# A change to a kernel

A Trainium2 kernel in Tile. Each change is traced through the code before it is run; then its result is given, and at the end why.

## The inputs

From the reference program:

~~~python
D_MODEL = 2048
BATCH = 1
SEQ = 512
DEPTH = 1
CTX_LEN = 256
GRID_W = 64
N_HEADS = 8
N_KV_HEADS = 2
HEAD_DIM = 128
GROUP = N_HEADS // N_KV_HEADS
ATTN_WIDTH = N_HEADS * HEAD_DIM
KV_WIDTH = N_KV_HEADS * HEAD_DIM
CONV_WIDTH = D_MODEL - ATTN_WIDTH
CONV_GROUPS = 16
CONV_K = 3
IN_WIDTH = ATTN_WIDTH + 2 * KV_WIDTH + 3 * CONV_WIDTH
D_FF = 5632
ROPE_THETA = 10000.0
ROPE_AXIS_DIM = HEAD_DIM // 2
Q_BLOCK = 128
EPS = 1e-6
N_MOD = 6
kernel_name = "hybrid_gqa_shortconv_convffn_dit"
_drawn_inputs = setup_inputs
def setup_inputs(seed: int = 0) -> dict:
    key = jax.random.key(seed)
    ks = jax.random.split(key, 20)
    f32 = jnp.float32
    nrm = lambda k, s, sc: jax.random.normal(k, s, f32) * sc
    return {
        "x": nrm(ks[0], (BATCH, SEQ, D_MODEL), 1.0),
        "c": nrm(ks[1], (BATCH, D_MODEL), 1.0),
        "ctx": nrm(ks[2], (BATCH, CTX_LEN, D_MODEL), 1.0),
        "c_ctx": nrm(ks[3], (D_MODEL,), 1.0),
        "w_ada": nrm(ks[4], (DEPTH, D_MODEL, N_MOD * D_MODEL), 0.5 * D_MODEL ** -0.5),
        "b_ada": nrm(ks[5], (DEPTH, N_MOD * D_MODEL), 0.01),
        "norm1_w": 1.0 + nrm(ks[6], (DEPTH, D_MODEL), 0.02),
        "w_in": nrm(ks[7], (DEPTH, D_MODEL, IN_WIDTH), D_MODEL ** -0.5),
        "q_norm_w": 1.0 + nrm(ks[8], (DEPTH, HEAD_DIM), 0.02),
        "k_norm_w": 1.0 + nrm(ks[9], (DEPTH, HEAD_DIM), 0.02),
        "conv_w": nrm(ks[10], (DEPTH, CONV_K, CONV_WIDTH), CONV_K ** -0.5),
        "attn_out_norm_w": 1.0 + nrm(ks[11], (DEPTH, ATTN_WIDTH), 0.02),
        "conv_out_norm_w": 1.0 + nrm(ks[12], (DEPTH, CONV_WIDTH), 0.02),
        "w_o": nrm(ks[13], (DEPTH, D_MODEL, D_MODEL), D_MODEL ** -0.5),
        "norm2_w": 1.0 + nrm(ks[14], (DEPTH, D_MODEL), 0.02),
        "w_ffn_up": nrm(ks[15], (DEPTH, D_MODEL, 2 * D_FF), D_MODEL ** -0.5),
        "ffn_conv_w": nrm(ks[16], (DEPTH, CONV_K, 2 * D_FF), CONV_K ** -0.5),
        "w_ffn_down": nrm(ks[17], (DEPTH, D_FF, D_MODEL), D_FF ** -0.5),
        "final_norm_w": 1.0 + nrm(ks[18], (D_MODEL,), 0.02),
    }
def setup_inputs(seed=0):
    import zlib
    import numpy as np
    out = dict(_drawn_inputs(seed))
    spreads = {}
    factors = {'b_ada': 3.565,
     'norm1_w': 7.475,
     'q_norm_w': 8.0,
     'k_norm_w': 8.0,
     'attn_out_norm_w': 8.0,
     'conv_out_norm_w': 8.0,
     'norm2_w': 8.0,
     'final_norm_w': 2.844}
    for name, (base, spread) in spreads.items():
        noise = np.random.default_rng([zlib.crc32(name.encode()), seed]).standard_normal(out[name].shape)
        drawn = base * np.exp(spread * noise) if base else spread * noise
        out[name] = __import__('jax').numpy.asarray(drawn.astype(out[name].dtype))
    for name, factor in factors.items():
        out[name] = (out[name] * factor).astype(out[name].dtype)
    return out
~~~

## The kernel

This version passes the check below.

~~~python
import math
from contextlib import ExitStack
import numpy as np
import concourse.bass as bass
import concourse.tile as tile
from concourse import mybir
from concourse._compat import with_exitstack
F32 = mybir.dt.float32
F32R = mybir.dt.float32r
AF = mybir.ActivationFunctionType
ALU = mybir.AluOpType
MUL, ADD, SUB, POW = ALU.mult, ALU.add, ALU.subtract, ALU.pow
P = 128
D = 2048
KT = D // P
T = 512
NT = T // P
C = 256
S = T + C
H = 8
HKV = 2
GRID_W = 64
DFF = 5632
FT = DFF // P
CH = 4
EPS = 1e-6
THETA = 10000.0
COLS = [
    ("b_ada", 96), ("norm1_w", 16), ("norm2_w", 16), ("final_norm_w", 16),
    ("q_norm_w", 1), ("k_norm_w", 1), ("attn_out_norm_w", 8), ("conv_out_norm_w", 8),
    ("conv_w", 24), ("ffn_conv_w", 264),
]
COFF = {}
_o = 0
for _n, _w in COLS:
    COFF[_n] = _o
    _o += _w
NCOL = _o
def r(ap):
    return ap.bitcast(F32R)
@with_exitstack
def tile_hybrid_block(ctx: ExitStack, tc: tile.TileContext, a: dict, out: bass.AP):
    nc = tc.nc
    pe, act, dve, pool, sp = nc.tensor, nc.scalar, nc.vector, nc.gpsimd, nc.sync
    PS = bass.MemoryType.PSUM
    cp = ctx.enter_context(tc.tile_pool(name="cp", bufs=1))
    sm = ctx.enter_context(tc.tile_pool(name="sm", bufs=4))
    wp = ctx.enter_context(tc.tile_pool(name="wp", bufs=3))
    hx = ctx.enter_context(tc.tile_pool(name="hx", bufs=40))
    tp = ctx.enter_context(tc.tile_pool(name="tp", bufs=7))
    dp = ctx.enter_context(tc.tile_pool(name="dp", bufs=1, space=bass.MemoryType.DRAM))
    def big(name):
        return hx.tile([P, T], F32, tag="hx", name=name)
    def tmp(name, n=T):
        return tp.tile([P, T], F32, tag="t", name=name)[:, :n]
    cols = cp.tile([P, NCOL], F32, name="cols")
    sp.dma_start(out=cols, in_=a["cols"])
    ident = cp.tile([P, P], F32, name="ident")
    sp.dma_start(out=ident, in_=a["ident"])
    def col(name, i):
        o = COFF[name] + i
        return cols[:, o:o + 1]
    ones = cp.tile([P, P], F32, name="ones")
    dve.memset(ones, 1.0)
    half = cp.tile([P, 8], F32, name="half")
    dve.memset(half, -0.5)
    sel = cp.tile([P, H, H], F32, name="sel")
    dve.memset(sel, 0.0)
    for h in range(H):
        dve.memset(sel[:, h, h:h + 1], 1.0)
    mod = cp.tile([P, 96], F32, name="mod")
    modc = cp.tile([P, 32], F32, name="modc")
    sil = cp.tile([P, D], F32, name="sil")
    rstd_c = cp.tile([P, T], F32, name="rstd_c")
    accs = cp.tile([P, T], F32, name="accs")
    kraw = [cp.tile([P, T], F32, name=f"kraw{i}") for i in range(HKV)]
    cacc, rcx = kraw[0][:, :C], kraw[0][:, C:]
    acca, rstd_a = kraw
    xp = dp.tile([P, KT, T], F32, name="xp")
    yd = dp.tile([P, 8, T], F32, name="yd")
    warm = sm.tile([P, 8], F32, tag="warm", name="warm", bufs=1)
    pool.tensor_tensor(out=warm, in0=ones[:, :8], in1=half, op=POW)
    def split_w(wr, n, eng=None):
        wh = wp.tile([P, 1024], F32, tag="wh", name="wh")
        wl = wp.tile([P, 1024], F32, tag="wl", name="wl")
        act.copy(r(wh[:, :n]), wr[:, :n])
        (eng or dve).tensor_tensor(out=r(wl[:, :n]), in0=wr[:, :n], in1=wh[:, :n], op=SUB)
        return wh, wl
    behind = [None]
    def fetch_w(dst, src):
        behind[0] = sp.dma_start(out=dst, in_=src).ins.name
    def fetch(dst, src):
        i = sp.dma_start(out=dst, in_=src).ins
        if behind[0] is not None:
            tc.add_manual_dep(i, behind[0], mybir.DependencyInfo(
                mybir.DependencyClass.NoSync, mybir.DependencyReason.DATA), reason="pace")
    def load_w(src, n, eng=None):
        wr = wp.tile([P, 1024], F32, tag="wr", name="wr", bufs=4)
        fetch_w(wr[:, :n], src)
        return split_w(wr, n, eng)
    def mm3(ps, wh, wl, xh, xl, start, stop):
        pe.matmul(ps, r(wh), r(xh), start=start, stop=False)
        pe.matmul(ps, r(wh), r(xl), start=False, stop=False)
        pe.matmul(ps, r(wl), r(xh), start=False, stop=stop)
    def matvec(src, s, dst, tile_, eng=None, add=None):
        acc = sm.tile([P, 2], F32, tag="acc", name="acc")
        for i in range(2):
            wr = tile_()
            fetch(wr, src[:, 1024 * i:1024 * (i + 1)])
            si = s[:, i * 1024:(i + 1) * 1024]
            if eng is None:
                dve.tensor_tensor_reduce(out=wr, in0=wr, in1=si, op0=MUL, op1=ADD,
                                         scale=1.0, scalar=0.0, accum_out=acc[:, i:i + 1])
            else:
                eng.tensor_tensor(out=wr, in0=wr, in1=si, op=MUL)
                act.activation(wr, wr, AF.Identity, accum_out=acc[:, i:i + 1])
        if add is None:
            dve.tensor_tensor(out=dst, in0=acc[:, 0:1], in1=acc[:, 1:2], op=ADD)
        else:
            dve.scalar_tensor_tensor(out=dst, in0=acc[:, 0:1], scalar=acc[:, 1:2], in1=add,
                                     op0=ADD, op1=ADD)
    def ada(j, s, dst, tile_, eng=None):
        matvec(a["w_ada"][j], s, dst, tile_, eng, col("b_ada", j))
    def scale1(dst, w):
        dve.tensor_scalar(out=dst, in0=dst, scalar1=1.0, scalar2=w, op0=ADD, op1=MUL)
    def rstd_cols(src, n, width):
        v = sm.tile([P, 16], F32, tag="rv", name="rv")[:, :n]
        dve.tensor_scalar(out=v, in0=src, scalar1=1.0 / width, scalar2=EPS, op0=MUL, op1=ADD)
        q = sm.tile([P, 16], F32, tag="rq", name="rq")[:, :n]
        for i in range(0, n, 8):
            e = min(i + 8, n)
            pool.tensor_tensor(out=q[:, i:e], in0=v[:, i:e], in1=half[:, :e - i], op=POW)
        return q
    def spread(q, nt, psb):
        dg = tmp("dg", nt * P)
        for t in range(nt):
            dve.tensor_scalar(out=dg[:, t * P:(t + 1) * P], in0=ident, scalar1=q[:, t:t + 1],
                              scalar2=None, op0=MUL)
        pe.matmul(psb, ones, dg, start=True, stop=True)
    def rstd_bcast(acc, nt, width, psum, dst):
        ps = psum("st")
        for t in range(nt):
            pe.matmul(ps[:, 2 * t:2 * t + 2], acc[:, t * P:(t + 1) * P], ones[:, :2],
                      start=True, stop=True)
        q = rstd_cols(ps[:, 0:2 * nt:2], nt, width)
        spread(q, nt, ps[:, :nt * P])
        act.copy(dst, ps[:, :nt * P])
    def shift_split(t, bias, hi, lo):
        act.activation(r(hi), t, AF.Identity, bias=bias)
        dve.scalar_tensor_tensor(out=r(lo), in0=t, scalar=bias, in1=hi, op0=ADD, op1=SUB)
    def conv3(dst, src, w, w0, w1, w2):
        act.activation(dst, src, AF.Identity, scale=w1)
        n = w
        dve.scalar_tensor_tensor(out=dst[:, 1:n], in0=src[:, :n - 1], scalar=w0,
                                 in1=dst[:, 1:n], op0=MUL, op1=ADD)
        dve.scalar_tensor_tensor(out=dst[:, :n - 1], in0=src[:, 1:n], scalar=w2,
                                 in1=dst[:, :n - 1], op0=MUL, op1=ADD)
    def add_square(acc, src, first, n=T, eng=None):
        if first:
            act.activation(acc, src, AF.Square)
        else:
            s = tmp("sq", n)
            act.activation(s, src, AF.Square)
            (eng or pool).tensor_tensor(out=acc, in0=acc, in1=s, op=ADD)
    arx = ctx.enter_context(ExitStack())
    arp = arx.enter_context(tc.tile_pool(name="arp", bufs=3, side="right"))
    def ar_tile():
        return arp.tile([P, 1024], F32, tag="ar", name="ar")
    def wr_tile():
        return wp.tile([P, 1024], F32, tag="wr", name="wr", bufs=4)
    psx = ctx.enter_context(ExitStack())
    psA = psx.enter_context(tc.tile_pool(name="psA", bufs=8, space=PS, reuse_waits="tile"))
    def psum(name):
        return psA.tile([P, T], F32, tag="ps", name=name)
    def load_silu(dst, src):
        rows = [wr_tile() for _ in range(2)]
        for i in range(2):
            sp.dma_start(out=rows[i][0:1, :],
                         in_=src[i * 1024:(i + 1) * 1024].rearrange("(o k) -> o k", o=1))
        for j in range(4):
            ps = psum("cb")
            pe.matmul(ps, ones[0:1, :], rows[j // 2][0:1, (j % 2) * T:(j % 2 + 1) * T],
                      start=True, stop=True)
            act.activation(dst[:, j * T:(j + 1) * T], ps, AF.Silu)
    hh = [big(f"hh{k}") for k in range(KT)]
    hl = [big(f"hl{k}") for k in range(KT)]
    qraw = [None] * H
    NQ = 7
    with tc.tile_pool(name="xpl", bufs=16) as xpl:
        load_silu(sil, a["c"])
        xt = []
        acc, rx = kraw[1], rstd_c
        def sh1(k):
            ada(k, sil, mod[:, k:k + 1], ar_tile)
        g0 = [psum(f"g0_{i}") for i in range(NQ)]
        for k in range(KT):
            x = xpl.tile([P, T], F32, tag="x", name="x")
            fetch(x, a["x"][:, k])
            xt.append(x)
            sc = mod[:, 16 + k:17 + k]
            ada(16 + k, sil, sc, ar_tile)
            scale1(sc, col("norm1_w", k))
            act.activation(r(hh[k]), x, AF.Identity, scale=sc)
            dve.scalar_tensor_tensor(out=r(hl[k]), in0=x, scalar=sc, in1=hh[k], op0=MUL, op1=SUB)
            wh, wl = load_w(a["w_g0"][k], NQ * P, pool)
            add_square(acc, x, k == 0, eng=dve)
            for i in range(NQ):
                sl = slice(i * P, (i + 1) * P)
                mm3(g0[i], wh[:, sl], wl[:, sl], hh[k], hl[k], k == 0, k == KT - 1)
        sh1(0)
        rstd_bcast(acc, NT, D, psum, rx)
        for i in range(NQ):
            qraw[i] = big(f"q{i}")
            dve.tensor_tensor(out=qraw[i], in0=g0[i], in1=rx, op=MUL)
        g0 = [psum(f"g1_{i}") for i in range(7)]
        for k in range(KT):
            if k + 1 < KT:
                sh1(k + 1)
            t = tmp("hm")
            dve.scalar_tensor_tensor(out=t, in0=xt[k], scalar=mod[:, 16 + k:17 + k], in1=rx,
                                     op0=MUL, op1=MUL)
            shift_split(t, mod[:, k:k + 1], hh[k], hl[k])
            wh, wl = load_w(a["w_g1"][k], 7 * P, pool)
            for i in range(7):
                sl = slice(i * P, (i + 1) * P)
                mm3(g0[i], wh[:, sl], wl[:, sl], hh[k], hl[k], k == 0, k == KT - 1)
    ab = ctx.enter_context(ExitStack())
    kvp = ab.enter_context(tc.tile_pool(name="kvp", bufs=1, reuse_waits="tile"))
    cs = kvp.tile([P, T], F32, name="cs")
    sn = kvp.tile([P, T], F32, name="sn")
    Kh = [kvp.tile([P, S], F32, name=f"Kh{i}") for i in range(HKV)]
    Kl = [kvp.tile([P, S], F32, name=f"Kl{i}") for i in range(HKV)]
    Vh = kvp.tile([P, S // P, HKV * P], F32, name="Vh")
    Vl = kvp.tile([P, S // P, HKV * P], F32, name="Vl")
    qs = kvp.tile([P, NT, H], F32, name="qs")
    qsn = kvp.tile([P, NT, H], F32, name="qsn")
    qb = kvp.tile([P, H], F32, name="qb")
    with tc.tile_pool(name="scp", bufs=1, reuse_waits="tile") as scp:
        shb = scp.tile([P, D], F32, tag="row", name="shb")
        for j in range(4):
            ps = psum("shb")
            spread(mod[:, 4 * j:4 * j + 4], 4, ps)
            act.copy(shb[:, j * T:(j + 1) * T], ps)
        silc = scp.tile([P, D], F32, tag="row", name="silc")
        fillers = []
        def fill(n):
            for _ in range(n):
                if fillers:
                    fillers.pop(0)()
        def ctx_stat(k):
            x = tmp("cx", C)
            sp.dma_start(out=x, in_=a["ctx"][:, k])
            add_square(cacc, x, k == 0, C)
        def ada_c(j):
            ada(j, silc, modc[:, j:j + 1], ar_tile, pool if j % 2 else None)
            if j >= 16:
                scale1(modc[:, j:j + 1], col("norm1_w", j - 16))
        for i in range(NQ):
            fillers.append(lambda i=i: matvec(a["w_qt"][i], shb, qb[:, i:i + 1], ar_tile))
        fillers.append(lambda: load_silu(silc, a["c_ctx"]))
        for j in range(32):
            fillers.append(lambda j=j: ada_c(j))
            if j % 2:
                fillers.append(lambda j=j: ctx_stat(j // 2))
        for j in range(32, 38):
            fillers.append(lambda j=j: ada(j, sil, mod[:, j:j + 1], ar_tile, pool if j % 2 else None))
        def conv_group(g, pb, pc, ph):
            c = tmp("cc")
            act.copy(c, pc)
            dve.tensor_tensor(out=c, in0=c, in1=ph, op=MUL)
            u = tmp("cu")
            conv3(u, c, T, col("conv_w", g), col("conv_w", 8 + g), col("conv_w", 16 + g))
            dve.tensor_tensor(out=u, in0=u, in1=pb, op=MUL)
            add_square(accs, u, g == 0)
            sp.dma_start(out=yd[:, g], in_=u)
        def project(m):
            ps = psum("pj")
            for hf in range(2):
                wh, wl = load_w(a["w_in"][m, :, hf * 1024:(hf + 1) * 1024], 1024)
                for kk in range(8):
                    k = hf * 8 + kk
                    sl = slice(kk * P, (kk + 1) * P)
                    mm3(ps, wh[:, sl], wl[:, sl], hh[k], hl[k], k == 0, k == KT - 1)
            return ps
        def tables(w):
            sp.dma_start(out=cs, in_=a["cos"])
            sp.dma_start(out=sn, in_=a["sin"])
            act.activation(cs, cs, AF.Identity, scale=w)
            act.activation(sn, sn, AF.Identity, scale=w)
        def rope(src, dst, eng):
            t2 = tmp("r2")
            for qd in range(4):
                i0, o0 = qd * 32, (qd ^ 1) * 32
                eng.tensor_tensor(out=t2[o0:o0 + 32, :], in0=src[i0:i0 + 32, :],
                                  in1=sn[i0:i0 + 32, :], op=MUL)
            eng.tensor_tensor(out=dst, in0=src, in1=cs, op=MUL)
            eng.tensor_tensor(out=dst, in0=dst, in1=t2, op=ADD)
        def head_rows(sqs, n):
            ps = psum("hr")
            nh = len(sqs)
            for i, s in enumerate(sqs):
                pe.matmul(ps[:nh, :n], sel[:, i, :nh], s, start=i == 0, stop=i == nh - 1)
            rows = tmp("rows", n)
            act.copy(rows[:nh], ps[:nh, :n])
            pt = psum("ht")
            for t in range(n // P):
                pe.transpose(pt[:, t * nh:(t + 1) * nh], rows[:nh, t * P:(t + 1) * P],
                             ident[:nh, :nh])
            return pt
        kst = []
        def k_evac(i, ps):
            act.copy(kraw[i], ps)
            s = tmp("ksq")
            act.activation(s, ps, AF.Square)
            kst.append(s)
        def q_finish(h):
            if h >= H:
                return
            q = tmp("qf")
            if h < NQ:
                act.activation(q, qraw[h], AF.Identity, bias=qb[:, h:h + 1])
            else:
                act.copy(q, qraw[h])
            s = tmp("qsq")
            act.activation(s, q, AF.Square)
            rope(q, qraw[h], pool)
            pe.matmul(hr[:H, :], sel[:, h, :], s, start=h == 0, stop=h == H - 1)
        def k_finish():
            tables(col("k_norm_w", 0))
            pt = head_rows(kst, T)
            q = rstd_cols(pt[:, :8], 8, P)
            for i in range(HKV):
                t = tmp("kr")
                rope(kraw[i], t, pool)
                psb = psum("kb")
                spread(q[:, i:8:2], NT, psb)
                dve.tensor_tensor(out=t, in0=t, in1=psb, op=MUL)
                act.copy(r(Kh[i][:, :T]), t)
                dve.tensor_tensor(out=r(Kl[i][:, :T]), in0=t, in1=Kh[i][:, :T], op=SUB)
        k_evac(0, g0[6])
        ps = project(9)
        conv_group(0, g0[0], g0[1], g0[2])
        fill(3)
        k_evac(1, ps)
        ps = project(7)
        conv_group(1, g0[3], g0[4], g0[5])
        fill(3)
        qraw[7] = big("q7")
        act.copy(qraw[7], ps)
        k_finish()
        for g in range(2, 8):
            pc = project(20 + g)
            if g == 3:
                tables(col("q_norm_w", 0))
                hr = psum("qr")
            if g >= 3:
                q_finish(2 * g - 6)
            fill(3)
            ph = project(28 + g)
            if 3 <= g < 7:
                q_finish(2 * g - 5)
            fill(3)
            pb = project(12 + g)
            fill(3)
            conv_group(g, pb, pc, ph)
        pv = [psum(f"v{t}") for t in range(NT)]
        for ch in range(4):
            wh, wl = load_w(a["w_v"][:, ch * 1024:(ch + 1) * 1024], 1024)
            for kk in range(4):
                k = ch * 4 + kk
                sl = slice(kk * 256, (kk + 1) * 256)
                for t in range(NT):
                    ts = slice(t * P, (t + 1) * P)
                    o = pv[t][:, :256]
                    pe.matmul(o, r(hh[k][:, ts]), r(wh[:, sl]), start=k == 0, stop=False)
                    pe.matmul(o, r(hh[k][:, ts]), r(wl[:, sl]), start=False, stop=False)
                    pe.matmul(o, r(hl[k][:, ts]), r(wh[:, sl]), start=False, stop=k == KT - 1)
        def v_evac(t, ps):
            act.copy(r(Vh[:, t, :]), ps[:, :256])
            dve.tensor_tensor(out=r(Vl[:, t, :]), in0=ps[:, :256], in1=Vh[:, t, :], op=SUB)
        for t in range(NT):
            v_evac(t, pv[t])
        fill(100)
        rstd_bcast(cacc, C // P, D, psum, rcx)
        rstd_bcast(accs, NT, 1024, psum, rstd_c)
        pck = [psum(f"ck{i}") for i in range(HKV)]
        pcv = [psum(f"cv{i}") for i in range(C // P)]
        def ctx_kv(k2):
            wh, wl = load_w(a["w_kv"][k2], 1024)
            for kk in range(2):
                k = k2 * 2 + kk
                x = tmp("cx", C)
                sp.dma_start(out=x, in_=a["ctx"][:, k])
                dve.scalar_tensor_tensor(out=x, in0=x, scalar=modc[:, 16 + k:17 + k], in1=rcx,
                                         op0=MUL, op1=MUL)
                hc = tmp("hc")
                hi, lo = hc[:, :C], hc[:, C:]
                shift_split(x, modc[:, k:k + 1], hi, lo)
                for i in range(HKV):
                    sl = slice(kk * 512 + i * P, kk * 512 + (i + 1) * P)
                    mm3(pck[i][:, :C], wh[:, sl], wl[:, sl], hi, lo, k == 0, k == KT - 1)
                sl = slice(kk * 512 + 256, kk * 512 + 512)
                for t in range(C // P):
                    ts = slice(t * P, (t + 1) * P)
                    o = pcv[t][:, :256]
                    pe.matmul(o, r(hi[:, ts]), r(wh[:, sl]), start=k == 0, stop=False)
                    pe.matmul(o, r(hi[:, ts]), r(wl[:, sl]), start=False, stop=False)
                    pe.matmul(o, r(lo[:, ts]), r(wh[:, sl]), start=False, stop=k == KT - 1)
        def ctx_finish():
            for t in range(C // P):
                v_evac(NT + t, pcv[t])
            sqs = []
            for i in range(HKV):
                s = tmp("csq", C)
                act.activation(s, pck[i][:, :C], AF.Square)
                sqs.append(s)
            pt = head_rows(sqs, C)
            q = rstd_cols(pt[:, :4], 4, P)
            for i in range(HKV):
                psb = psum("kb")
                spread(q[:, i:4:2], C // P, psb[:, :C])
                kb = tmp("kbs", C)
                act.copy(kb, psb[:, :C])
                t = tmp("kct", C)
                dve.scalar_tensor_tensor(out=t, in0=pck[i][:, :C], scalar=col("k_norm_w", 0),
                                         in1=kb, op0=MUL, op1=MUL)
                act.copy(r(Kh[i][:, T:]), t)
                dve.tensor_tensor(out=r(Kl[i][:, T:]), in0=t, in1=Kh[i][:, T:], op=SUB)
        for k2 in range(KT // 2):
            ctx_kv(k2)
        ctx_finish()
        rows = tmp("rows")
        act.copy(rows[:H], hr[:H, :])
        pt = psum("qt")
        for t in range(NT):
            pe.transpose(pt[:, t * H:(t + 1) * H], rows[:H, t * P:(t + 1) * P], ident[:H, :H])
        for t in range(NT):
            q = rstd_cols(pt[:, t * H:(t + 1) * H], H, P)
            dve.tensor_scalar(out=qs[:, t, :], in0=q, scalar1=P ** -0.5, scalar2=None, op0=MUL)
            dve.tensor_scalar(out=qsn[:, t, :], in0=q, scalar1=-(P ** -0.5), scalar2=None, op0=MUL)
    psx.close()
    with tc.tile_pool(name="psS", bufs=2, space=PS, reuse_waits="tile") as psS, \
            tc.tile_pool(name="psB", bufs=1, space=PS, reuse_waits="tile") as psB, \
            tc.tile_pool(name="pp", bufs=4, reuse_waits="tile") as pp:
        def psum(name, bufs=1):
            return psB.tile([P, T], F32, tag=name, name=name, bufs=bufs)
        ch_, cl_ = [], []
        for g in range(8):
            hi, lo = big("ch"), big("cl")
            y = tmp("y")
            sp.dma_start(out=y, in_=yd[:, g])
            act.activation(r(hi), y, AF.Identity, scale=col("conv_out_norm_w", g))
            dve.scalar_tensor_tensor(out=r(lo), in0=y, scalar=col("conv_out_norm_w", g),
                                     in1=hi, op0=MUL, op1=SUB)
            ch_.append(hi)
            cl_.append(lo)
        ah, al = [], []
        units = [(h, pr) for h in range(H) for pr in range(2)]
        qhl, probs = {}, {}
        def split_q(h):
            qh, ql = tmp("qh"), tmp("ql")
            act.copy(r(qh), qraw[h])
            pool.tensor_tensor(out=r(ql), in0=qraw[h], in1=qh, op=SUB)
            qhl[h] = (qh, ql)
        def scores(u):
            h, pr = units[u]
            kv = h // (H // HKV)
            qh, ql = qhl[h]
            probs[u] = []
            for tt in range(2):
                t = pr * 2 + tt
                ts = slice(t * P, (t + 1) * P)
                sc = psS.tile([P, 2 * T], F32, tag="sc", name="sc")
                for o, n in ((0, T), (T, C)):
                    sl = slice(o, o + n)
                    pe.matmul(sc[:, sl], r(qh[:, ts]), r(Kh[kv][:, sl]), start=True, stop=False)
                    pe.matmul(sc[:, sl], r(qh[:, ts]), r(Kl[kv][:, sl]), start=False, stop=False)
                    pe.matmul(sc[:, sl], r(ql[:, ts]), r(Kh[kv][:, sl]), start=False, stop=True)
                st = sm.tile([P, 4], F32, tag="st4", name="st4", bufs=8)
                dve.reduce_max(out=st[:, 0:1], in_=sc[:, :S], axis=mybir.AxisListType.X)
                dve.tensor_tensor(out=st[:, 1:2], in0=st[:, 0:1], in1=qsn[:, t, h:h + 1], op=MUL)
                p_ = pp.tile([P, S], F32, tag="p", name="p")
                act.activation(p_, sc[:, :S], AF.Exp, bias=st[:, 1:2], scale=qs[:, t, h:h + 1],
                               accum_out=st[:, 2:3])
                dve.reciprocal(st[:, 3:4], st[:, 2:3])
                if tt:
                    act.activation(p_, p_, AF.Identity, scale=st[:, 3:4])
                else:
                    dve.tensor_scalar(out=p_, in0=p_, scalar1=st[:, 3:4], scalar2=None, op0=MUL)
                probs[u].append(p_)
        def values(u):
            h, pr = units[u]
            kv = h // (H // HKV)
            Pn = probs.pop(u)
            if pr == 0:
                ah.append(big("ah"))
                al.append(big("al"))
            hi, lo = ah[h], al[h]
            po = psum("po")[:, :256]
            for k2 in range(S // P // 2):
                pt = psum("pt", 2)
                for kk in range(2):
                    for tt in range(2):
                        k = k2 * 2 + kk
                        pe.transpose(pt[:, kk * 256 + tt * P:kk * 256 + (tt + 1) * P],
                                     Pn[tt][:, k * P:(k + 1) * P], ident)
                ph, pl = big("ph"), big("pl")
                act.copy(r(ph), pt)
                dve.tensor_tensor(out=r(pl), in0=pt, in1=ph, op=SUB)
                for kk in range(2):
                    k = k2 * 2 + kk
                    vs = slice(kv * P, (kv + 1) * P)
                    mm3(po, Vh[:, k, vs], Vl[:, k, vs], ph[:, kk * 256:(kk + 1) * 256],
                        pl[:, kk * 256:(kk + 1) * 256], k == 0, k == S // P - 1)
            ts = slice(pr * 256, (pr + 1) * 256)
            add_square(acca[:, ts], po, h == 0, 256)
            act.activation(r(hi[:, ts]), po, AF.Identity, scale=col("attn_out_norm_w", h))
            dve.scalar_tensor_tensor(out=r(lo[:, ts]), in0=po, scalar=col("attn_out_norm_w", h),
                                     in1=hi[:, ts], op0=MUL, op1=SUB)
        split_q(0)
        scores(0)
        for u in range(len(units)):
            if u + 1 < len(units):
                if units[u + 1][1] == 1 and units[u][0] + 1 < H:
                    split_q(units[u][0] + 1)
                scores(u + 1)
            values(u)
        later = [j for k in range(KT) for j in (64 + k, 48 + k)]
        early = list(range(38, 48))
        def ada2(n, eng=None):
            for _ in range(n):
                if later:
                    j = later.pop(0)
                    ada(j, sil, mod[:, j:j + 1], ar_tile, eng)
                    if j >= 64:
                        scale1(mod[:, j:j + 1], col("norm2_w", j - 64))
        for m in range(KT):
            if early:
                j = early.pop(0)
                ada(j, sil, mod[:, j:j + 1], ar_tile, pool if j % 2 else None)
            ps = psum("oc")
            wh, wl = load_w(a["w_o"][m, :, 1024:], 1024, pool)
            for k in range(8):
                sl = slice(k * P, (k + 1) * P)
                mm3(ps, wh[:, sl], wl[:, sl], ch_[k], cl_[k], k == 0, k == 7)
            xr = (cs, sn)[m % 2]
            sp.dma_start(out=xr, in_=a["x"][:, m])
            dve.scalar_tensor_tensor(out=ps, in0=ps, scalar=mod[:, 32 + m:33 + m], in1=rstd_c,
                                     op0=MUL, op1=MUL)
            dve.tensor_tensor(out=xr, in0=ps, in1=xr, op=ADD)
            sp.dma_start(out=xp[:, m], in_=xr)
            ada2(1)
    ab.close()
    psD = ctx.enter_context(tc.tile_pool(name="psD", bufs=8, space=PS, reuse_waits="tile"))
    def psum(name):
        return psD.tile([P, T], F32, tag="ps", name=name)
    xsp = ctx.enter_context(tc.tile_pool(name="xsp", bufs=16, reuse_waits="tile"))
    xs = []
    rstd_bcast(acca, NT, 1024, psum, rstd_a)
    for m in range(KT):
        ps = psum("oa")
        wh, wl = load_w(a["w_o"][m, :, :1024], 1024, pool)
        for k in range(8):
            sl = slice(k * P, (k + 1) * P)
            mm3(ps, wh[:, sl], wl[:, sl], ah[k], al[k], k == 0, k == 7)
        x = xsp.tile([P, T], F32, tag="xs", name="xs")
        sp.dma_start(out=x, in_=xp[:, m])
        dve.scalar_tensor_tensor(out=ps, in0=ps, scalar=mod[:, 32 + m:33 + m], in1=rstd_a,
                                 op0=MUL, op1=MUL)
        dve.tensor_tensor(out=x, in0=ps, in1=x, op=ADD)
        add_square(accs, x, m == 0, eng=dve if m > 12 else pool)
        xs.append(x)
        ada2(1)
    rx2 = rstd_c
    rstd_bcast(accs, NT, D, psum, rx2)
    arx.close()
    fp = ctx.enter_context(tc.tile_pool(name="fp", bufs=8, reuse_waits="tile"))
    def gate(i, pa, pg):
        ua, ug = tmp("ua"), tmp("ug")
        conv3(ua, pa, T, col("ffn_conv_w", i), col("ffn_conv_w", 88 + i),
              col("ffn_conv_w", 176 + i))
        conv3(ug, pg, T, col("ffn_conv_w", 44 + i), col("ffn_conv_w", 132 + i),
              col("ffn_conv_w", 220 + i))
        act.activation(ug, ug, AF.Silu)
        pool.tensor_tensor(out=ua, in0=ua, in1=ug, op=MUL)
        if (i // CH) % 2:
            hi, lo = big("fh"), big("fl")
        else:
            hi = fp.tile([P, T], F32, tag="hid", name="fh")
            lo = fp.tile([P, T], F32, tag="hid", name="fl")
        act.copy(r(hi), ua)
        pool.tensor_tensor(out=r(lo), in0=ua, in1=hi, op=SUB)
        return hi, lo
    hh, hl, hid = [], [], []
    g0 = [psum(f"u0_{i}") for i in range(6)]
    for k in range(KT):
        t = tmp("hm")
        dve.scalar_tensor_tensor(out=t, in0=xs[k], scalar=mod[:, 64 + k:65 + k], in1=rx2,
                                 op0=MUL, op1=MUL)
        hi, lo = big("hh"), big("hl")
        shift_split(t, mod[:, 48 + k:49 + k], hi, lo)
        hh.append(hi)
        hl.append(lo)
        wh, wl = load_w(a["w_u0"][k], 6 * P)
        for i in range(6):
            sl = slice(i * P, (i + 1) * P)
            mm3(g0[i], wh[:, sl], wl[:, sl], hi, lo, k == 0, k == KT - 1)
    for i in range(3):
        hid.append(gate(i, g0[i], g0[3 + i]))
    def up(m):
        ps = psum("up")
        for hf in range(2):
            wh, wl = load_w(a["w_up"][m, :, hf * 1024:(hf + 1) * 1024], 1024)
            for kk in range(8):
                k = hf * 8 + kk
                sl = slice(kk * P, (kk + 1) * P)
                mm3(ps, wh[:, sl], wl[:, sl], hh[k], hl[k], k == 0, k == KT - 1)
        return ps
    def down(c, ts=slice(0, T), last=False):
        n = ts.stop - ts.start
        for m2 in range(KT // 2):
            wh, wl = load_w(a["w_dn"][c, :, m2 * 1024:(m2 + 1) * 1024], 1024)
            for mm in range(2):
                m = m2 * 2 + mm
                ps = psum("dn")[:, :n]
                for kk in range(CH):
                    sl = slice((mm * CH + kk) * P, (mm * CH + kk + 1) * P)
                    hi, lo = hid[c * CH + kk]
                    mm3(ps, wh[:, sl], wl[:, sl], hi[:, ts], lo[:, ts], kk == 0, kk == CH - 1)
                x = xs[m][:, ts]
                dve.scalar_tensor_tensor(out=x, in0=ps, scalar=mod[:, 80 + m:81 + m],
                                         in1=x, op0=MUL, op1=ADD)
                if last:
                    add_square(accs[:, ts], x, m == 0, n, eng=dve if m > 12 else pool)
    g2 = [80 + j for j in range(16)]
    for i in range(3, FT):
        pa = up(i)
        pg = up(FT + i)
        hid.append(gate(i, pa, pg))
        for _ in range(4):
            if g2:
                j = g2.pop(0)
                ada(j, sil, mod[:, j:j + 1], wr_tile)
        if i % CH == 2 and i > CH:
            down(i // CH - 1)
    rf = rstd_c
    for hf in range(2):
        ts = slice(hf * 256, (hf + 1) * 256)
        down(FT // CH - 1, ts, True)
        rstd_bcast(accs[:, ts], 2, D, psum, rf[:, ts])
        for m2 in range(KT // 2):
            t = tmp("of").rearrange("p (a n) -> p a n", a=2)
            for mm in range(2):
                m = m2 * 2 + mm
                x = xs[m][:, ts]
                if m2 % 3 == 2:
                    act.activation(x, x, AF.Identity, scale=col("final_norm_w", m))
                    pool.tensor_tensor(out=t[:, mm], in0=x, in1=rf[:, ts], op=MUL)
                else:
                    dve.scalar_tensor_tensor(out=t[:, mm], in0=x, scalar=col("final_norm_w", m),
                                             in1=rf[:, ts], op0=MUL, op1=MUL)
            sp.dma_start(out=out[:, 2 * m2:2 * m2 + 2, ts], in_=t)
def _pk(w, m_tiles):
    k, m = w.shape
    return w.reshape(k // P, P, m_tiles, m // m_tiles).transpose(2, 1, 0, 3)
def _layout(inputs):
    i = {k: np.asarray(v) for k, v in inputs.items()}
    d = {}
    d["x"] = i["x"][0].T.reshape(KT, P, T).transpose(1, 0, 2)
    d["ctx"] = i["ctx"][0].T.reshape(KT, P, C).transpose(1, 0, 2)
    d["c"] = i["c"][0]
    d["c_ctx"] = i["c_ctx"]
    d["w_ada"] = i["w_ada"][0].T.reshape(96, P, D)
    w_in = i["w_in"][0]
    d["w_in"] = _pk(w_in, 36).reshape(36, P, D)
    t = w_in.reshape(KT, P, 36, P)
    d["w_g0"] = t[:, :, :7].reshape(KT, P, 7 * P)
    d["w_g1"] = t[:, :, [12, 20, 28, 13, 21, 29, 8]].reshape(KT, P, 7 * P)
    d["w_qt"] = w_in[:, :7 * P].T.reshape(7, P, D)
    d["w_v"] = w_in[:, 1280:1536].reshape(KT, P, 256).transpose(1, 0, 2).reshape(P, KT * 256)
    d["w_kv"] = w_in[:, 1024:1536].reshape(KT // 2, 2, P, 512).transpose(0, 2, 1, 3).reshape(KT // 2, P, 1024)
    d["w_o"] = _pk(i["w_o"][0], KT).reshape(KT, P, D)
    w_up = i["w_ffn_up"][0]
    d["w_up"] = _pk(w_up, 88).reshape(88, P, D)
    d["w_u0"] = w_up.reshape(KT, P, 88, P)[:, :, [0, 1, 2, 44, 45, 46]].reshape(KT, P, 6 * P)
    w_dn = i["w_ffn_down"][0]
    d["w_dn"] = w_dn.reshape(FT // CH, CH, P, KT, P).transpose(0, 2, 3, 1, 4).reshape(FT // CH, P, KT * CH * P)
    cs = []
    for n, w in COLS:
        v = i[n]
        if n in ("conv_w", "ffn_conv_w"):
            v = v[0]
        cs.append(v.reshape(w, P).T)
    d["cols"] = np.concatenate(cs, axis=1)
    d["ident"] = np.eye(P, dtype=np.float32)
    hf = P // 4
    freqs = (np.float32(THETA) ** (-np.arange(hf, dtype=np.float32) / np.float32(hf))).astype(np.float32)
    tok = np.arange(T)
    pos = np.stack([tok // GRID_W, tok % GRID_W]).astype(np.float32)
    ang = (pos[:, None, :] * freqs[None, :, None]).astype(np.float32)
    cos, sin = np.cos(ang), np.sin(ang)
    d["cos"] = np.stack([cos, cos], axis=1).reshape(P, T)
    d["sin"] = np.stack([sin, -sin], axis=1).reshape(P, T)
    return {k: np.ascontiguousarray(v, dtype=np.float32) for k, v in d.items()}
def kernel(**inputs):
    import concourse.bacc as _bacc
    import concourse.tile as _tile
    from concourse.bass_utils import run_bass_kernel_spmd as _run
    arrays = _layout(inputs)
    nc = _bacc.Bacc("TRN2", target_bir_lowering=False, num_devices=1)
    feeds, aps = {}, {}
    for name, v in arrays.items():
        feeds[f"in_{name}_dram"] = v
        aps[name] = nc.dram_tensor(f"in_{name}_dram", v.shape, F32, kind="ExternalInput").ap()
    out = nc.dram_tensor("out_0_dram", (P, KT, T), F32, kind="ExternalOutput").ap()
    with _tile.TileContext(nc, schedule_with_timeline_sim=True) as tc:
        tile_hybrid_block(tc, aps, out)
    res = _run(nc, [feeds], core_ids=[0]).results[0]["out_0_dram"]
    res = np.asarray(res).reshape(P, KT, T).transpose(2, 1, 0).reshape(1, T, D)
    return np.ascontiguousarray(res)
~~~

## The check

Each version is built for the chip and then run in the instruction-level simulator with its race detector on. The run must end, and the outputs must be finite and agree with the reference within bounds. A version can fail by a data race, a semaphore race, a deadlock, NaN or inf, wrong values, a read of memory that it has not written, or a refusal by the build. The simulator fills memory that was never written with NaN and refuses most reads of bytes that still belong to an earlier tile. Tile gives a tile its slot at its first write; tiles of one tag take their slots in the order in which the code first writes them, while other ready work may be reordered; a deadlock over slots is found when the kernel is built.

## Change 1, to the kernel above

~~~diff
--- before.py
+++ after.py
@@ -236,12 +236,21 @@
     qsn = kvp.tile([P, NT, H], F32, name="qsn")
     qb = kvp.tile([P, H], F32, name="qb")
     with tc.tile_pool(name="scp", bufs=1, reuse_waits="tile") as scp:
-        shb = scp.tile([P, D], F32, tag="row", name="shb")
-        for j in range(4):
-            ps = psum("shb")
-            spread(mod[:, 4 * j:4 * j + 4], 4, ps)
-            act.copy(shb[:, j * T:(j + 1) * T], ps)
         silc = scp.tile([P, D], F32, tag="row", name="silc")
+        qacc = scp.tile([P, 2, H], F32, tag="qacc", name="qacc")
+        shb = {}
+        def shift_row(i):
+            shb[i] = scp.tile([P, 2 * T], F32, tag="shb", name="shb")
+            for j in range(2):
+                ps = psum("shb")
+                o = 8 * i + 4 * j
+                spread(mod[:, o:o + 4], 4, ps)
+                act.copy(shb[i][:, j * T:(j + 1) * T], ps)
+        def shift_dot(i, h):
+            wr = ar_tile()
+            fetch(wr, a["w_qt"][h, :, 1024 * i:1024 * (i + 1)])
+            dve.tensor_tensor_reduce(out=wr, in0=wr, in1=shb[i], op0=MUL, op1=ADD, scale=1.0,
+                                     scalar=0.0, accum_out=qacc[:, i, h:h + 1])
         fillers = []
         def fill(n):
             for _ in range(n):
@@ -252,16 +261,22 @@
             sp.dma_start(out=x, in_=a["ctx"][:, k])
             add_square(cacc, x, k == 0, C)
         def ada_c(j):
-            ada(j, silc, modc[:, j:j + 1], ar_tile, pool if j % 2 else None)
+            ada(j, silc, modc[:, j:j + 1], ar_tile, pool if j % 3 == 2 else None)
             if j >= 16:
                 scale1(modc[:, j:j + 1], col("norm1_w", j - 16))
-        for i in range(NQ):
-            fillers.append(lambda i=i: matvec(a["w_qt"][i], shb, qb[:, i:i + 1], ar_tile))
-        fillers.append(lambda: load_silu(silc, a["c_ctx"]))
+        load_silu(silc, a["c_ctx"])
+        shift_row(0)
+        dots = [lambda i=i, h=h: shift_dot(i, h) for i in range(2) for h in range(NQ)]
+        dots.insert(NQ, lambda: shift_row(1))
+        dots.append(lambda: dve.tensor_tensor(out=qb, in0=qacc[:, 0, :], in1=qacc[:, 1, :], op=ADD))
+        cq = []
         for j in range(32):
-            fillers.append(lambda j=j: ada_c(j))
+            cq.append(lambda j=j: ada_c(j))
             if j % 2:
-                fillers.append(lambda j=j: ctx_stat(j // 2))
+                cq.append(lambda j=j: ctx_stat(j // 2))
+        while dots:
+            fillers += [dots.pop(0), cq.pop(0)]
+        fillers += cq
         for j in range(32, 38):
             fillers.append(lambda j=j: ada(j, sil, mod[:, j:j + 1], ar_tile, pool if j % 2 else None))
         def conv_group(g, pb, pc, ph):
@@ -272,9 +287,11 @@
             conv3(u, c, T, col("conv_w", g), col("conv_w", 8 + g), col("conv_w", 16 + g))
             dve.tensor_tensor(out=u, in0=u, in1=pb, op=MUL)
             add_square(accs, u, g == 0)
-            sp.dma_start(out=yd[:, g], in_=u)
-        def project(m):
-            ps = psum("pj")
+            if g < 7:
+                sp.dma_start(out=yd[:, g], in_=u)
+            return u
+        def project(m, ps=None):
+            ps = psum("pj") if ps is None else ps
             for hf in range(2):
                 wh, wl = load_w(a["w_in"][m, :, hf * 1024:(hf + 1) * 1024], 1024)
                 for kk in range(8):
@@ -340,51 +357,53 @@
         k_evac(0, g0[6])
         ps = project(9)
         conv_group(0, g0[0], g0[1], g0[2])
-        fill(3)
+        fill(4)
         k_evac(1, ps)
         ps = project(7)
         conv_group(1, g0[3], g0[4], g0[5])
-        fill(3)
+        fill(4)
         qraw[7] = big("q7")
         act.copy(qraw[7], ps)
         k_finish()
-        for g in range(2, 8):
-            pc = project(20 + g)
-            if g == 3:
-                tables(col("q_norm_w", 0))
-                hr = psum("qr")
-            if g >= 3:
-                q_finish(2 * g - 6)
-            fill(3)
-            ph = project(28 + g)
-            if 3 <= g < 7:
-                q_finish(2 * g - 5)
-            fill(3)
-            pb = project(12 + g)
-            fill(3)
-            conv_group(g, pb, pc, ph)
-        pv = [psum(f"v{t}") for t in range(NT)]
-        for ch in range(4):
+        todo = list(range(H))
+        def triplet(g, n):
+            ps = []
+            for i, m in enumerate((20, 28, 12)):
+                ps.append(project(m + g))
+                if 4 <= g < 7 and todo:
+                    q_finish(todo.pop(0))
+                fill(n)
+            conv_group(g, ps[2], ps[0], ps[1])
+        triplet(2, 4)
+        triplet(3, 4)
+        tables(col("q_norm_w", 0))
+        hr = psum("qr")
+        for g in range(4, 7):
+            triplet(g, 4)
+        while len(fillers) > 6:
+            fill(1)
+        rstd_bcast(cacc, C // P, D, psum, rcx)
+        pv = [psum(f"v{t}") for t in range(NT // 2)]
+        pck, pcv = psum("ck"), psum("cv")
+        def half_bank(ps, i):
+            return ps[:, i * 256:(i + 1) * 256]
+        def mm3_half(ps, i, wh, wl, xh, xl, k):
+            o = half_bank(ps, i)
+            first, last = k == 0 and i == 0, k == KT - 1 and i == 1
+            pe.matmul(o, r(wh), r(xh), start=first, stop=False, skip_group_check=True)
+            pe.matmul(o, r(wh), r(xl), start=False, stop=False, skip_group_check=True)
+            pe.matmul(o, r(wl), r(xh), start=False, stop=last, skip_group_check=True)
+        def v_chunk(ch):
             wh, wl = load_w(a["w_v"][:, ch * 1024:(ch + 1) * 1024], 1024)
             for kk in range(4):
                 k = ch * 4 + kk
                 sl = slice(kk * 256, (kk + 1) * 256)
                 for t in range(NT):
                     ts = slice(t * P, (t + 1) * P)
-                    o = pv[t][:, :256]
-                    pe.matmul(o, r(hh[k][:, ts]), r(wh[:, sl]), start=k == 0, stop=False)
-                    pe.matmul(o, r(hh[k][:, ts]), r(wl[:, sl]), start=False, stop=False)
-                    pe.matmul(o, r(hl[k][:, ts]), r(wh[:, sl]), start=False, stop=k == KT - 1)
+                    mm3_half(pv[t // 2], t % 2, hh[k][:, ts], hl[k][:, ts], wh[:, sl], wl[:, sl], k)
         def v_evac(t, ps):
-            act.copy(r(Vh[:, t, :]), ps[:, :256])
-            dve.tensor_tensor(out=r(Vl[:, t, :]), in0=ps[:, :256], in1=Vh[:, t, :], op=SUB)
-        for t in range(NT):
-            v_evac(t, pv[t])
-        fill(100)
-        rstd_bcast(cacc, C // P, D, psum, rcx)
-        rstd_bcast(accs, NT, 1024, psum, rstd_c)
-        pck = [psum(f"ck{i}") for i in range(HKV)]
-        pcv = [psum(f"cv{i}") for i in range(C // P)]
+            act.copy(r(Vh[:, t, :]), ps)
+            dve.tensor_tensor(out=r(Vl[:, t, :]), in0=ps, in1=Vh[:, t, :], op=SUB)
         def ctx_kv(k2):
             wh, wl = load_w(a["w_kv"][k2], 1024)
             for kk in range(2):
@@ -398,21 +417,18 @@
                 shift_split(x, modc[:, k:k + 1], hi, lo)
                 for i in range(HKV):
                     sl = slice(kk * 512 + i * P, kk * 512 + (i + 1) * P)
-                    mm3(pck[i][:, :C], wh[:, sl], wl[:, sl], hi, lo, k == 0, k == KT - 1)
+                    mm3_half(pck, i, wh[:, sl], wl[:, sl], hi, lo, k)
                 sl = slice(kk * 512 + 256, kk * 512 + 512)
                 for t in range(C // P):
                     ts = slice(t * P, (t + 1) * P)
-                    o = pcv[t][:, :256]
-                    pe.matmul(o, r(hi[:, ts]), r(wh[:, sl]), start=k == 0, stop=False)
-                    pe.matmul(o, r(hi[:, ts]), r(wl[:, sl]), start=False, stop=False)
-                    pe.matmul(o, r(lo[:, ts]), r(wh[:, sl]), start=False, stop=k == KT - 1)
+                    mm3_half(pcv, t, hi[:, ts], lo[:, ts], wh[:, sl], wl[:, sl], k)
         def ctx_finish():
             for t in range(C // P):
-                v_evac(NT + t, pcv[t])
+                v_evac(NT + t, half_bank(pcv, t))
             sqs = []
             for i in range(HKV):
                 s = tmp("csq", C)
-                act.activation(s, pck[i][:, :C], AF.Square)
+                act.activation(s, half_bank(pck, i), AF.Square)
                 sqs.append(s)
             pt = head_rows(sqs, C)
             q = rstd_cols(pt[:, :4], 4, P)
@@ -422,38 +438,36 @@
                 kb = tmp("kbs", C)
                 act.copy(kb, psb[:, :C])
                 t = tmp("kct", C)
-                dve.scalar_tensor_tensor(out=t, in0=pck[i][:, :C], scalar=col("k_norm_w", 0),
+                dve.scalar_tensor_tensor(out=t, in0=half_bank(pck, i), scalar=col("k_norm_w", 0),
                                          in1=kb, op0=MUL, op1=MUL)
                 act.copy(r(Kh[i][:, T:]), t)
                 dve.tensor_tensor(out=r(Kl[i][:, T:]), in0=t, in1=Kh[i][:, T:], op=SUB)
-        for k2 in range(KT // 2):
-            ctx_kv(k2)
+        for ch in range(4):
+            v_chunk(ch)
+            ctx_kv(2 * ch)
+            ctx_kv(2 * ch + 1)
+            fill(1)
+        for t in range(NT):
+            v_evac(t, half_bank(pv[t // 2], t % 2))
         ctx_finish()
-        rows = tmp("rows")
-        act.copy(rows[:H], hr[:H, :])
-        pt = psum("qt")
-        for t in range(NT):
-            pe.transpose(pt[:, t * H:(t + 1) * H], rows[:H, t * P:(t + 1) * P], ident[:H, :H])
-        for t in range(NT):
-            q = rstd_cols(pt[:, t * H:(t + 1) * H], H, P)
-            dve.tensor_scalar(out=qs[:, t, :], in0=q, scalar1=P ** -0.5, scalar2=None, op0=MUL)
-            dve.tensor_scalar(out=qsn[:, t, :], in0=q, scalar1=-(P ** -0.5), scalar2=None, op0=MUL)
+        def q_scales():
+            rows = tmp("rows")
+            act.copy(rows[:H], hr[:H, :])
+            pt = psum("qt")
+            for t in range(NT):
+                pe.transpose(pt[:, t * H:(t + 1) * H], rows[:H, t * P:(t + 1) * P], ident[:H, :H])
+            for t in range(NT):
+                q = rstd_cols(pt[:, t * H:(t + 1) * H], H, P)
+                dve.tensor_scalar(out=qs[:, t, :], in0=q, scalar1=P ** -0.5, scalar2=None, op0=MUL)
+                dve.tensor_scalar(out=qsn[:, t, :], in0=q, scalar1=-(P ** -0.5), scalar2=None,
+                                  op0=MUL)
+        q_scales()
     psx.close()
     with tc.tile_pool(name="psS", bufs=2, space=PS, reuse_waits="tile") as psS, \
             tc.tile_pool(name="psB", bufs=1, space=PS, reuse_waits="tile") as psB, \
             tc.tile_pool(name="pp", bufs=4, reuse_waits="tile") as pp:
         def psum(name, bufs=1):
             return psB.tile([P, T], F32, tag=name, name=name, bufs=bufs)
-        ch_, cl_ = [], []
-        for g in range(8):
-            hi, lo = big("ch"), big("cl")
-            y = tmp("y")
-            sp.dma_start(out=y, in_=yd[:, g])
-            act.activation(r(hi), y, AF.Identity, scale=col("conv_out_norm_w", g))
-            dve.scalar_tensor_tensor(out=r(lo), in0=y, scalar=col("conv_out_norm_w", g),
-                                     in1=hi, op0=MUL, op1=SUB)
-            ch_.append(hi)
-            cl_.append(lo)
         ah, al = [], []
         units = [(h, pr) for h in range(H) for pr in range(2)]
         qhl, probs = {}, {}
@@ -519,10 +533,27 @@
                                      in1=hi[:, ts], op0=MUL, op1=SUB)
         split_q(0)
         scores(0)
+        scores(1)
+        pc, ph, pb = project(27, psum("pt", 2)), project(35, psum("pt", 2)), project(19, psum("oc"))
+        y7 = conv_group(7, pb, pc, ph)
+        ch_, cl_ = [], []
+        for g in range(8):
+            hi, lo = big("ch"), big("cl")
+            if g < 7:
+                y = tmp("y")
+                sp.dma_start(out=y, in_=yd[:, g])
+            else:
+                y = y7
+            act.activation(r(hi), y, AF.Identity, scale=col("conv_out_norm_w", g))
+            dve.scalar_tensor_tensor(out=r(lo), in0=y, scalar=col("conv_out_norm_w", g),
+                                     in1=hi, op0=MUL, op1=SUB)
+            ch_.append(hi)
+            cl_.append(lo)
+        rstd_bcast(accs, NT, 1024, lambda n: psum("oc"), rstd_c)
         for u in range(len(units)):
-            if u + 1 < len(units):
-                if units[u + 1][1] == 1 and units[u][0] + 1 < H:
-                    split_q(units[u][0] + 1)
+            if 1 < u + 1 < len(units):
+                if units[u + 1][1] == 0:
+                    split_q(units[u + 1][0])
                 scores(u + 1)
             values(u)
         later = [j for k in range(KT) for j in (64 + k, 48 + k)]
~~~

### Trace

1. Hunks in order.
   - `shb` becomes two `[P, 2 * T]` tiles of tag `shb` (one slot). `qacc` `[P, 2, H]` is new. `silc` now has tag `row` to itself.
   - `ada_c` uses the pool engine for j % 3 == 2. `load_silu(silc)` and `shift_row(0)` run early. `dots` and `cq` interleave in `fillers`.
   - `conv_group` returns `u` and skips the store for g = 7. `project` takes an optional bank.
   - Fill counts go to 4, and triplets cover g = 2..6. `pv`, `pck` and `pcv` pack two groups per bank. V and context work interleave.
   - `q_scales` wraps the old q-scale code. Group 7 and the `ch`/`cl` work move after `scores(1)`. `split_q` and `scores` are re-timed.

2. Space, since `scp` grows.
   - `cp`: 1824 + 512 + 512 + 32 + 256 + 384 + 128 + 8192 + 2048 + 2048 + 4096 = 20032.
   - `sm`: 32 + 128 + 256 + 256 + 256 = 928.
   - `wp` 40960, `hx` 81920, `tp` 14336, `arp` 12288. Subtotal 170464.
   - `kvp`: 28672 + 128 + 128 + 32 = 28960, giving 199424.
   - `scp`: 8192 + 64 + 4096 = 12352, giving 211776.
   - The Trainium skill's SBUF page leaves about 208 KiB usable on trn2. It fits by about 1,200 bytes. The attention phase, with `pp` at 12288, reaches 211712.

3. Shift rows. `o = 8 * i + 4 * j` gives columns 0, 4, 8, 12, so the two tiles cover mod 0..15 as before. `dots.insert(NQ, ...)` puts `shift_row(1)` at index 7, after `shift_dot(0, 6)`, the last reader of the single `shb` slot, and before `shift_dot(1, 0)`. There is no slot cycle.

4. Who writes every byte of `qacc`? The writes are `accum_out=qacc[:, i, h:h + 1]` under `for i in range(2) for h in range(NQ)`, and NQ = 7. First trip writes (0, 0), a middle trip (0, 6), last (1, 6). Columns [0, 7] and [1, 7] get no write, and no memset covers the tile. The reader is `dve.tensor_tensor(out=qb, in0=qacc[:, 0, :], in1=qacc[:, 1, :], op=ADD)`. `qacc` has H = 8 in its last dimension, so the read spans columns 0..7 of each row. Elements [0, 7] and [1, 7] are read unwritten on every partition.

5. Could those bytes hold something harmless? With pools laid out in order, `scp` starts at about 199424 - 12288 = 187136 on the left side, and `qacc` follows `row` at about 195328. The earlier `xpl` ended at 158176 + 32768 = 190944. The bytes lie above it, and the right-side `arp` starts higher. No earlier tile wrote them, so they would carry the NaN fill. Under another layout they would be an old tile's bytes, which is refused as well. The result `qb[:, 7]` is never used, because `q_finish` takes the bias only for `h < NQ`. So no NaN reaches the output; the fault is the read itself.

6. Is that add surely executed? `dots` has 14 + 1 + 1 = 16 entries, so the add sits at filler index 30. Fills run 4 + 4 + 12 + 12 = 32 before triplet 4. It runs, and the first `q_finish` follows it.

7. The interleaved `cq` starts [ada 0, ada 1, stat 0, ada 2, ...], landing at filler indices 1, 3, 5, 7. Before `k_finish`, two `fill(4)` calls take indices 0..7, so `ctx_stat(0)` runs. It writes `cacc` by `act.activation(acc, src, AF.Square)`, and `cacc` is `kraw[0][:, :C]`. `k_evac(0, g0[6])` had already stored raw K there, and `rope(kraw[0], t, pool)` reads it later in `k_finish`. Tile orders these three in code order, so rope takes squared context for tokens 0..255 of KV head 0. In the old code only six `w_qt` dots came before `k_finish`. This is a second certain fault: finite but wrong K for four query heads. Also `cacc` keeps its sum, since rope only reads `kraw[0]`.

8. Filler totals: 16 + 48 + 6 = 70. Taken by triplet 6: 8 + 24 + 36 = 68. Two remain and the `while` does nothing. All 16 `ctx_stat` calls are past by index 63, so `rstd_bcast(cacc, ...)` has its sum. The `fill(1)` calls finish `mod` 36 and 37.

9. `todo` holds 8 heads and triplets 4..6 offer 9 places, so head 7 issues its `stop=True`. `hr` is created before its first write in triplet 4.

10. Packed banks. For `pv[0]` at k = 0, i = 0 the first matmul has `start=True`, and i = 1 has none. The Trainium skill's PSUM page says a start clears bits over the whole 2 KiB bank in the written quadrants, and a matmul without it overwrites where bits are clear. Halves are disjoint columns 0..255 and 256..511, so both sums begin cleanly in code order. Later trips (k = 7, k = 15) have no start. Peak banks are 2 + 1 + 1 + `hr` = 5 of 8. `ctx_finish` adds a few short-lived ones.

11. Late group 7. `psS` takes 4 banks, `psB` takes `po` 1, `pt` 2, `oc` 1, total 8. Projects 27 and 35 hold both `pt`, 19 holds `oc`; `conv_group` frees all three before `rstd_bcast` takes `oc` and `values(0)` takes `pt`. Each vector op there has at most one PSUM input.

12. Slots of `hx`: 32 for `hh`/`hl` plus 8 for q fill all 40. The `ch` tiles first write after project 19, the last reader of `hh`. `pp` has 4 slots: `scores(0)` and `scores(1)` fill them, and the next scores come at u = 1 after `values(0)` pops two. `split_q(1)` also comes at u = 1. In tag `t`, `y7` plus one `y` plus `qh`, `ql` stay under 7. No cycle appears.

13. Weighing. No refusal or slot cycle was found in the build. Two faults are certain on every schedule: the read of `qacc[:, :, 7]`, and `cacc` overwriting K. The first is met in the middle of the run; the second would show only in the output comparison. The forecast is a stop on the unwritten read, with wrong values behind it if that read were let through.

Verdict before the run: it reads memory that it has not written, or goes out of bounds (chance of passing: 3 in 100).

### Result

The version read memory that it had not written, or went out of bounds.

~~~text
RuntimeError: Attempt to read data for sbuf tensor qacc_1531 (id: 314) accessed memory that's partially uninitialized
~~~

## Trying a fix

Step 4 holds the cause: `qacc_1531` is `qacc`, partially uninitialized because columns 7 are read but never written. The repair limits both inputs and the output of the add to `NQ` columns. Step 7's overwrite of `kraw[0]` by `ctx_stat(0)` is a separate fault and must be mended too: the second `fill(4)` moves behind `k_finish`.

~~~diff
--- before.py
+++ after.py
@@ -269,5 +269,6 @@
         dots = [lambda i=i, h=h: shift_dot(i, h) for i in range(2) for h in range(NQ)]
         dots.insert(NQ, lambda: shift_row(1))
-        dots.append(lambda: dve.tensor_tensor(out=qb, in0=qacc[:, 0, :], in1=qacc[:, 1, :], op=ADD))
+        dots.append(lambda: dve.tensor_tensor(out=qb[:, :NQ], in0=qacc[:, 0, :NQ],
+                                              in1=qacc[:, 1, :NQ], op=ADD))
         cq = []
         for j in range(32):
@@ -362,8 +363,8 @@
         ps = project(7)
         conv_group(1, g0[3], g0[4], g0[5])
-        fill(4)
         qraw[7] = big("q7")
         act.copy(qraw[7], ps)
         k_finish()
+        fill(4)
         todo = list(range(H))
         def triplet(g, n):
~~~

The add now reads only the 14 sums that `shift_dot` writes, and `q_finish` takes no bias for head 7. Only filler indices 0..3 precede `k_finish`, so `ctx_stat(0)` at index 5 follows both `rope` reads of `kraw`. The count before triplet 4 stays 32, so the add at index 30 still precedes `q_finish(0)`. No tile grows. What remains is a hidden fault in the packed banks or in late group 7; passing is likely. Chance of passing: 87 in 100.

The patched version passed the check.

The run confirms that the patched version passes; it was not run on a chip. The narrowed add cures the reported read without a filler memset. Moving the second `fill(4)` behind `k_finish` puts `ctx_stat(0)` after the last use of raw K; no run tested that hunk alone. It keeps every entry of `fillers` and gives up only the earlier place in code of entries 4..7. The code shows no further place to mend.

## Why change 1 failed

The rule that decides the reported fault is the stated check: no read of memory that the version has not written. The old code had no such read, since it wrote and used `qb[:, i:i + 1]` for seven heads only.

For this fault only the checker objects. The stray sum lands in `qb[:, 7]`, which is not used, and columns do not mix, so a chip's result would not change.

The second fault rests on aliasing: a buffer may be reused only after the last reader of its old data. Code order had protected raw K, because the six fillers before `k_finish` were all `w_qt` dots.

The trace in hindsight. The forecast before the first run was right, and by the real cause. Steps 4 and 6 decided it. Step 5 rested on a guess about pool placement; the message's "uninitialized" agrees with it, without proving its addresses. The fault of step 7 was never shown by a run: its wrong values were not seen, but on a chip they would be real. The patched version does not have it, because `ctx_stat(0)` now follows `k_finish`. Its pass also settles, for the simulator and build, the space, slot and shared-bank doubts of steps 2 and 10 to 12.

To carry over. When per-head writes are gathered into one new tile and combined by one wide instruction, compare the loop's count (here NQ) with the tile's width (here H). When fillers are reordered, recheck which of them write into a shared buffer before its last reader.
